# A change to a kernel

A Trainium2 kernel in Tile. Each change is traced through the code before it is run; then its result is given, and at the end why.

## The inputs

From the reference program:

~~~python
D_MODEL = 2048
BATCH = 1
SEQ = 256
DEPTH = 1
D_MIX = D_MODEL
ATTN_WIDTH = D_MIX // 2
SSM_WIDTH = D_MIX - ATTN_WIDTH
DIFF_HEAD_DIM = 64
N_DIFF_HEADS = ATTN_WIDTH // (2 * DIFF_HEAD_DIM)
SSM_GROUP = 16
N_SSM_GROUPS = SSM_WIDTH // SSM_GROUP
SSM_STATE = 64
D_FF = ((8 * D_MODEL) // 3 + 255) // 256 * 256
Q_BLOCK = 128
DT_MIN = 1e-3
DT_MAX = 1e-1
LN_EPS = 1e-5
RMS_EPS = 1e-5
DEEPNORM_ALPHA = (2 * DEPTH) ** 0.25
DEEPNORM_BETA = (8 * DEPTH) ** -0.25
FFN_RES_WEIGHT = 0.5
N_SUBLAYERS = 3
IN_COLS = 3 * ATTN_WIDTH + SSM_WIDTH
kernel_name = 'hymba_style_diffattn_s5_macaron_deepnorm_adaln'
~~~

The reference program's inputs, by name, type and shape:

~~~text
x: float32 [1, 256, 2048]
c: float32 [1, 2048]
w_cond: float32 [1, 2048, 18432]
b_cond: float32 [1, 18432]
ffn1_w1: float32 [1, 2048, 5632]
ffn1_w3: float32 [1, 2048, 5632]
ffn1_w2: float32 [1, 5632, 2048]
w_in: float32 [1, 2048, 4096]
lambda_q1: float32 [1, 64]
lambda_k1: float32 [1, 64]
lambda_q2: float32 [1, 64]
lambda_k2: float32 [1, 64]
subln_g: float32 [1, 128]
ssm_a_re: float32 [1, 64, 64]
ssm_a_im: float32 [1, 64, 64]
ssm_log_dt: float32 [1, 64]
ssm_b_re: float32 [1, 64, 64, 16]
ssm_b_im: float32 [1, 64, 64, 16]
ssm_c_re: float32 [1, 64, 16, 64]
ssm_c_im: float32 [1, 64, 16, 64]
ssm_d: float32 [1, 1024]
glu_w: float32 [1, 1024, 1024]
glu_b: float32 [1, 1024]
w_out: float32 [1, 2048, 2048]
ffn2_w1: float32 [1, 2048, 5632]
ffn2_w3: float32 [1, 2048, 5632]
ffn2_w2: float32 [1, 5632, 2048]
ln_g: float32 [1, 3, 2048]
ln_b: float32 [1, 3, 2048]
~~~

## The kernel

This version passes the check below. Parts that the changes do not touch are left out, as marked.

~~~python
import math
from contextlib import ExitStack
import numpy as np
import concourse.bass as bass
import concourse.tile as tile
from concourse import mybir
from concourse.masks import make_identity
F32 = mybir.dt.float32
F32R = mybir.dt.float32r
I32 = mybir.dt.int32
AF = mybir.ActivationFunctionType
ALU = mybir.AluOpType
AX = mybir.AxisListType
D = 2048
T = 256
F = 5632
NK = D // 128
NF = F // 128
ALPHA = 2.0 ** 0.25
EPS = 1e-5
LAMBDA_INIT = 0.8 - 0.6 * math.exp(0.0)
PIECES = ((0, 16), (16, 16), (32, 12))
NH = 8
NG = 32
NSLAB = 12
GVB = 4
CH = 1024
# ... lines 28 to 34 stand in the diff
R_MX = (0.6, 1.0)
R_F2 = (1.0, 0.4)
R_SW = 72
AFF = (1, 66)
O_AT = (61, 69)
H_AT = 21
AV_AT = (57, 65)
S5_AT = 17
S5_STEP = 4
LOAD_X = 222
Z_AT = (230, 234)
MAGIC = 12582912.0
NEG = -1.0e30
class Later:
    def __init__(self, engine):
        self.engine, self.ops = engine, []
    def __getattr__(self, name):
        def call(out, *a, **k):
# ... lines 53 to 55 left out
            self.ops.append((0.07 + n / 960.0, lambda: getattr(self.engine, name)(out, *a, **k)))
# ... lines 57 to 60 left out
class Job:
    def __init__(self, mm, src, post=None, hold=False):
        self.mm, self.src, self.hold = mm, src, hold
        self.pre, self.post = [], [post] if post else []
def tile_layer(tc, A, out):
    nc = tc.nc
    V, S, PE, SP, GP = nc.vector, nc.scalar, nc.tensor, nc.sync, nc.gpsimd
    with ExitStack() as ctx:
        sb = ctx.enter_context(tc.tile_pool(name="sb", bufs=1))
        ring = ctx.enter_context(tc.tile_pool(name="ring", bufs=2))
        gvp = ctx.enter_context(tc.tile_pool(name="gvp", bufs=2))
        tmp = ctx.enter_context(tc.tile_pool(name="tmp", bufs=2))
# ... lines 73 to 75 left out
        def psum():
            return psp.tile([128, 512], F32, tag="ps", name="ps")
        def slab(name, dt=F32):
            return sb.tile([128, D], dt, tag="slab", name=name, bufs=NSLAB)
        def small(shape, name, bufs=2, dt=F32, tag=None):
            return tmp.tile(shape, dt, tag=tag or name, name=name, bufs=bufs)
        def w1(shape, name):
            return small(shape, name, 5, tag="w1")
        def w2(shape, name):
            return small(shape, name, 3, tag="w2")
# ... lines 86 to 94 left out
        ones = sb.tile([128, 1], F32, tag="ones", name="ones")
        V.memset(ones, 1.0)
# ... lines 97 to 101 left out
        shapes = dict(cT=(NK,), bcT=(9, NK), lngT=(3, NK), lnbT=(3, NK), s5a=(3, NG), s5d=(8,), glub=(8,), sublng=(1,))
        sizes = {k: int(np.prod(v)) for k, v in shapes.items()}
        cst = sb.tile([128, sum(sizes.values())], F32, tag="cst", name="cst")
        SP.dma_start(cst, A["cst"])
        view, o = {}, 0
        for k, v in shapes.items():
            x = cst[:, o:o + sizes[k]]
            view[k] = x.rearrange("p (a b) -> p a b", a=v[0]) if len(v) == 2 else x
            o += sizes[k]
        cT, bcT, lngT, lnbT, s5a, s5d, glub, sublng = (view[k] for k in shapes)
        lamv = w1([128, 4, 64], "lamv")
        SP.dma_start(lamv, A["lamv"].rearrange("(o a) b -> o a b", o=1).to_broadcast([128, 4, 64]))
        sc = sb.tile([128, NK], F32, tag="sc", name="sc")
        S.activation(sc, cT, AF.Silu)
        lam = sb.tile([128, 1], F32, tag="lam", name="lam")
        growD = dram.tile([3, D], F32, tag="growD", name="growD")
        scrA = dram.tile([8, 128, 1024], F32, tag="scrA", name="scrA")
        scrB = dram.tile([8, 128, D], F32, tag="scrB", name="scrB")
        KD = dram.tile([8, 128, 128], F32, tag="KD", name="KD")
        sD = dram.tile([1024, 4, 64], F32, tag="sD", name="sD")
# ... lines 122 to 133 stand in the diff
                rows = A["w_cond"][kt * 128:(kt + 1) * 128]
                if kind == "p":
                    SP.dma_start(t.rearrange("p (b x) -> p b x", b=2), rows[:, blk * D:(blk + 2) * D]
                                 .rearrange("p (b q x) -> p b q x", b=2, q=4)[:, :, i, :])
                else:
                    SP.dma_start(t, rows[:, blk * D + i * 1024:blk * D + (i + 1) * 1024])
                gv_tiles[n] = t
                gv_n["load"] += 1
        def gv_step():
            n = gv_n["done"]
            gv_load(n + GVB)
# ... lines 145 to 164 stand in the diff
                def finish():
                    p, gs, bt = P.pop("p"), GS[blk][:, ks], BT[blk][:, ks]
                    V.scalar_tensor_tensor(out=gs, in0=p[:, 4:8], scalar=1.0, in1=bcT[:, blk + 1, ks],
                                           op0=ALU.add, op1=ALU.add)
                    if blk == 0:
                        V.tensor_tensor(bt, p[:, 0:4], bcT[:, blk, ks], op=ALU.add)
                    else:
                        sub = blk // 3 - 1
                        V.tensor_tensor(bt, lnbT[:, sub, ks], gs, op=ALU.mult)
                        V.tensor_tensor(bt, bt, bcT[:, blk, ks], op=ALU.add)
                        V.tensor_tensor(bt, bt, p[:, 0:4], op=ALU.add)
                        V.tensor_tensor(gs, gs, lngT[:, sub, ks], op=ALU.mult)
                    st["ready", blk, i] = True
                    if ("xT", blk, i) in st:
                        modulate(blk, i)
# ... lines 180 to 182 left out
            sub = blk // 3
            def gate(q):
                def go():
                    p = psum()[0:1, :]
                    PE.matmul(p, ones, a[:, (q % 2) * 512:(q % 2 + 1) * 512], start=True, stop=False,
                              skip_group_check=True)
                    for j in range(4):
                        PE.matmul(p[:, j * 128:(j + 1) * 128], bcT[:, blk, 4 * q + j:4 * q + j + 1], ident,
                                  start=False, stop=j == 3, skip_group_check=True)
                    g = w2([1, 512], "grow")
                    V.tensor_scalar(g, p, 1.0, 1.0 if sub == 1 else 0.5, op0=ALU.add, op1=ALU.mult)
                    GP.dma_start(growD[sub:sub + 1, q * 512:(q + 1) * 512], g)
                    if q == 3:
                        st["ready", blk] = True
# ... lines 197 to 199 left out
        def modulate(blk, q):
            x = st.pop(("xT", blk, q))
            for k in range(4 * q, 4 * q + 4):
                put(kx(st["U"][0], k), kx(st["U"][1], k), x[:, (k % 4) * T:(k % 4 + 1) * T],
                    GS[blk][:, k:k + 1], BT[blk][:, k:k + 1], k % 2)
        pending = []
        def gv_later(n, f):
            pending.append(f)
# ... lines 208 to 211 left out
            stream.later(n, go)
        def gv_until(*key):
            while key not in st:
                if pending:
                    pending.pop(0)()
                else:
                    gv_step()
        def drain():
            st["gv_credit"] += st["gv_rate"]
            while st["gv_credit"] >= 1.0:
                st["gv_credit"] -= 1.0
                if gv_n["done"] < len(gv_order):
                    gv_step()
            st["s5_credit"] = min(st["s5_credit"], st["s5_rate"]) + st["s5_rate"]
            while bg5 and st["s5_credit"] > 0.0:
                cost, f = bg5.pop(0)
                f()
                st["s5_credit"] -= cost
        def drain_s5():
            while bg5:
                bg5.pop(0)[1]()
# ... lines 233 to 237 left out
        def pslab(name):
            return st["ph"].tile([128, D], F32, tag="pslab", name=name)
        def vexp(V, o, x, take, n=NG):
# ... lines 241 to 285 left out
        def cmul(V, ore, oim, ar, ai, br, bi, t1, t2, conj_im=False):
# ... lines 287 to 295 left out
        def s5_prep():
# ... lines 297 to 300 left out
            dt, mag, cs, sn, lr, li, kr, ki, u, v, r4, c4, s4, q1, q2, q3, q4 = (p2() for _ in range(17))
            W = {}
# ... lines 303 to 343 left out
            def quarter(q):
                def load():
# ... lines 346 to 348 left out
            def quarter_ops(q):
                g0 = 8 * q
                def go():
                    B = [v3(W["f"][1][:, 1280:1792], i) for i in range(4)]
# ... lines 353 to 366 left out
            def pads(b):
                def go():
                    X = W["X"][b % 2].rearrange("p (r g j e h) -> p r g j e h", r=2, g=4, j=4, e=2)
# ... lines 370 to 381 left out
            def mats(b):
                def go():
                    X, Fb, est = W["X"][b % 2], W["f"][b % 2], W["est"]
                    for r in range(2):
# ... lines 386 to 389 left out
                        S.copy(est[:, r * 512:(r + 1) * 512], p)
                    S.dma_start(scrA[b, :, 0:1024], est)
                    S.dma_start(scrB[b, :, 0:1280], Fb[:, 0:1280])
                    pk = psum()
                    for g in range(4):
                        for r in range(2):
                            PE.matmul(pk[32 * g:32 * g + 32, 0:128],
# ... lines 397 to 399 left out
                    ks = small([128, 128], "ks", 2)
                    S.copy(ks, pk[:, 0:128])
# ... lines 402 to 404 left out
            def tables(hf):
                g0 = 16 * hf
                def go():
                    if hf == 0:
                        for k in ("a", "b", "f", "X", "est", "dI", "c0"):
                            W.pop(k)
                        W["cs"], W["rt"] = slab("tabc"), slab("tabr")
                    x = W["cs"].rearrange("p (r g c) -> p r g c", r=2, c=64)
# ... lines 413 to 428 left out
                    def store():
                        d = scrB[4 * hf:4 * hf + 4, :, 1280:2048].rearrange("b p (r x) -> p b r x", r=3)
                        for r in range(3):
                            src = W["cs"][:, r * 1024:(r + 1) * 1024] if r < 2 else W["rt"][:, 0:1024]
                            GP.dma_start(d[:, :, r, :], src.rearrange("p (b x) -> p b x", b=4))
                        if hf == 1:
                            W.clear()
# ... lines 436 to 444 left out
                if q < 3:
                    rest += [(0.1, quarter(q + 1)), wait(4.0)]
            rest += [(0.0, tables(0)), wait(3.0), (0.0, tables(1))]
            return first, rest
        def lam_prep():
            pr = w1([128, 2, 64], "lampr")
            V.tensor_tensor(pr, lamv[:, 0:4:2, :], lamv[:, 1:4:2, :], op=ALU.mult)
            sm, ex = small([128, 2], "lams", 1), small([128, 2], "lame", 1)
            V.tensor_reduce(sm, pr, axis=AX.X, op=ALU.add)
            vexp(V, ex, sm, cells(w1([128, 256], "lamc")), 2)
            V.tensor_tensor(lam, ex[:, 0:1], ex[:, 1:2], op=ALU.subtract)
            V.tensor_scalar(lam, lam, LAMBDA_INIT, None, op0=ALU.add)
        class Stream:
            def __init__(self):
# ... lines 459 to 465 stand in the diff
                self.q += jobs
            def load_to(self, k):
                while self.ld < min(k, len(self.q), self.limit):
                    t = ring.tile([128, CH], F32, tag="raw", name="raw", bufs=RAW)
                    src = self.q[self.ld].src
# ... lines 471 to 492 stand in the diff
                    for f in self.due.pop(self.done, []):
                        f()
                    self.done += 1
                    if not j.hold:
                        self.split_to(self.done + AHEAD)
                        drain()
            def flush(self):
                while self.due:
                    for f in self.due.pop(min(self.due)):
                        f()
        stream = Stream()
        def pairs(name):
            return [slab(name + "h", F32R) for _ in range(2)], [slab(name + "l", F32R) for _ in range(2)]
        def kx(tiles, k, t0=0, t1=T):
            return tiles[k // 8][:, (k % 8) * T + t0:(k % 8) * T + t1]
        def put(hi, lo, src, scale, bias, on_act=0):
            f = w1([128, T], "uf")
            S.activation(f, src, AF.Identity, scale=scale, bias=bias)
            if on_act:
                S.copy(hi, f)
            else:
                V.tensor_copy(hi, f)
            V.tensor_tensor(lo, f, hi.bitcast(F32), op=ALU.subtract)
        mid = {}
        def between(k):
            if k in mid:
                mid.pop(k)()
        def form_a(p, hi, lo, UH, UL, k0, first, last):
            for k in range(8):
                w = hi[:, k * 128:(k + 1) * 128]
                PE.matmul(p, w, kx(UH, k0 + k), start=first and k == 0, stop=False)
                PE.matmul(p, w, kx(UL, k0 + k), start=False, stop=False)
            for k in range(8):
                PE.matmul(p, lo[:, k * 128:(k + 1) * 128], kx(UH, k0 + k), start=False, stop=last and k == 7)
        def form_b1(p, hi, lo, AH, AL, k0, t, first, last, c0=0, c1=512):
            ts = slice(t * 128, t * 128 + 128)
            p = p[:, 0:c1 - c0]
            for i in range(2):
                w = hi[:, i * 512 + c0:i * 512 + c1]
                PE.matmul(p, kx(AH, k0 + i, ts.start, ts.stop), w, start=first and i == 0, stop=False, skip_group_check=True)
                PE.matmul(p, kx(AL, k0 + i, ts.start, ts.stop), w, start=False, stop=False, skip_group_check=True)
            for i in range(2):
                PE.matmul(p, kx(AH, k0 + i, ts.start, ts.stop), lo[:, i * 512 + c0:i * 512 + c1],
                          start=False, stop=last and i == 1, skip_group_check=True)
        def form_b(pd, hi, lo, AH, AL, k0, first, last):
            for t, p in enumerate(pd):
                if isinstance(p, tuple):
                    for i in range(2):
                        form_b1(p[i], hi, lo, AH, AL, k0, t, first, last, 256 * i, 256 * i + 256)
                else:
                    form_b1(p, hi, lo, AH, AL, k0, t, first, last)
        def last_block(B, ops, db, sub):
            held = []
            def mk(k0, first, last, src):
                def mm(hi, lo):
                    form_b1(B["pd"][0], hi, lo, *ops(), k0, 0, first, last)
                    held.append((hi, lo, k0))
                    if not last:
                        return
                    residual(0, db, B["pd"][0])
                    ln_token(sub, 0)
                    for j, p in enumerate(B["pd"][1]):
# ... lines 555 to 561 stand in the diff
                return Job(mm, src, hold=True)
            return mk
# ... lines 564 to 582 stand in the diff
            V.bn_aggr(mv, st["st"][t])
            ve, rs = small([128, 1], "ve"), small([128, 1], "rs")
            V.tensor_scalar(ve, mv[:, 1:2], EPS, None, op0=ALU.add)
            sd = small([128, 1], "sd1")
            S.activation(sd, ve, AF.Sqrt)
# ... lines 588 to 609 stand in the diff
            cs = slice(h * 1024, (h + 1) * 1024)
            for x, n in zip(st["gb"], ("lng", "lnb")):
                SP.dma_start(x[:, cs], A[n][sub:sub + 1, cs].to_broadcast([128, 1024]))
# ... lines 613 to 619 stand in the diff
                        ps[k2] = psum()
                    for i in range(2):
                        PE.transpose(ps[k2][:, i * 256 + t * 128:i * 256 + (t + 1) * 128],
                                     st["Y"][t][:, (2 * k2 + i) * 128:(2 * k2 + i + 1) * 128], ident)
                    if t == 1:
                        then(k2, ps[k2])
        def turn_mod(blk):
            def then(k2, p):
                for i in range(2):
                    k = 2 * k2 + i
                    put(kx(st["U"][0], k), kx(st["U"][1], k), p[:, i * T:(i + 1) * T],
                        GS[blk][:, k:k + 1], BT[blk][:, k:k + 1], i)
            return then
        def affine(t, q, last):
            def go():
                gb, bb = st["gb"]
                cs = slice(q * 1024, (q + 1) * 1024)
                Y = st["X"][t][:, cs]
                V.tensor_tensor(Y, Y, gb[:, cs], op=ALU.mult)
                def add():
                    V.tensor_tensor(Y, Y, bb[:, cs], op=ALU.add)
                    if last:
                        st.pop("gb")
# ... lines 643 to 657 stand in the diff
                    if first and ms[0] == 0:
                        B["ko", f] = psum()
                    for a, x in enumerate(ms):
                        p = B["ko", f][:, x * 256:(x + 1) * 256]
                        for k in range(n):
                            between(k0 + k)
                            w = hi[:, (a * n + k) * 128:(a * n + k + 1) * 128]
                            PE.matmul(p, w, kx(st["U"][0], k0 + k), start=first and k == 0 and x == 0, stop=False,
                                      skip_group_check=True)
                            PE.matmul(p, w, kx(st["U"][1], k0 + k), start=False, stop=False, skip_group_check=True)
                    for a, x in enumerate(ms):
                        p = B["ko", f][:, x * 256:(x + 1) * 256]
                        for k in range(n):
                            PE.matmul(p, lo[:, (a * n + k) * 128:(a * n + k + 1) * 128], kx(st["U"][0], k0 + k),
# ... lines 672 to 690 stand in the diff
                else:
                    src = w13[f, m, :, k0 * 128:k1 * 128]
                return Job(mm, src, post if m != 0 else None)
            def up_post(p, slot):
                if slot == 0:
                    st["H"] = pairs("H")
                s, h = w1([128, T], "sg"), w1([128, T], "h")
                hh, hl = kx(st["H"][0], slot), kx(st["H"][1], slot)
                S.activation(s, p[:, 0:256], AF.Silu)
                def mul():
                    V.tensor_tensor(h, s, p[:, 256:512], op=ALU.mult)
                    stream.later(1, hi)
                def hi():
                    S.copy(hh, h)
                    stream.later(1, lo)
                def lo():
                    V.tensor_tensor(hl, h, hh.bitcast(F32), op=ALU.subtract)
                stream.later(1, mul)
            def mk_up(ft, m, h, slot):
                def mm(hi, lo):
                    if m == 0 and h == 0:
                        B["ps"] = psum()
                    form_a(B["ps"][:, m * 256:(m + 1) * 256], hi, lo, *st["U"], 8 * h, h == 0, h == 1)
                def post():
                    up_post(B["ps"], slot)
                return Job(mm, halves(w13[ft, m], h), post if m and h else None)
            def mk_down(pi, db, c, nch, f):
                def mm(hi, lo):
                    if c == 0:
                        B["pd"] = [psum(), (psum(), psum()) if pi == 2 and db == 3 else psum()]
                    form_b(B["pd"], hi, lo, *st["H"], c * 2, c == 0, c == nch - 1)
                def post():
                    cs = slice(db * 512, (db + 1) * 512)
                    if pi == 0 and db == 0:
                        st["Y"] = [slab("Y"), slab("Y")]
                    for t in range(2):
                        p, y = B["pd"][t], st["Y"][t][:, cs]
                        if pi == 0:
                            S.copy(y, p)
                        elif pi == 1:
                            V.tensor_tensor(y, p, y, op=ALU.add)
                        else:
                            residual(t, db, p)
                src = halves(w2[db, f // 4], f // 2 % 2)
                if pi == 2 and db == 3:
                    B["n"] = nch
                    if c >= nch - 4:
                        return tail(c * 2, c == 0, c == nch - 1, src)
                return Job(mm, src, post if c == nch - 1 else None)
            def load_gate():
                gv_until("ready", blk + 2)
                st["G"] = pslab("G")
                GP.dma_start(st["G"], growD[blk // 3:blk // 3 + 1, :].to_broadcast([128, D]))
            def z(t):
                def go():
                    Y, X = st["Y"][t], st["X"][t]
                    V.tensor_tensor(Y, Y, st["G"], op=ALU.mult)
                    stream.later(1, lambda: V.scalar_tensor_tensor(out=Y, in0=X, scalar=ALPHA, in1=Y,
                                                                   op0=ALU.mult, op1=ALU.add))
                    if t == 1:
# ... lines 751 to 766 stand in the diff
            jobs[LOAD_X + 4].post.append(load_gate)
            for t in range(2):
                jobs[Z_AT[t]].post.append(z(t))
            return jobs
        def mixer():
            jobs = []
            M = {}
            def chain(*fs):
                def go(i=0):
                    if fs[i]:
                        fs[i]()
                    if i + 1 < len(fs):
                        stream.later(1, lambda: go(i + 1))
                return go
            def mk_s(t, hf):
                def mm(hi, lo):
                    if hf == 0 and t % 2 == 0:
                        M["ps", t // 2] = psum()
                    M["pt"] = p = M["ps", t // 2][:, (t % 2) * T:(t % 2 + 1) * T]
                    for k in range(8):
                        between(8 * hf + k)
                        w = hi[:, k * 128:(k + 1) * 128]
                        PE.matmul(p, w, kx(st["U"][0], 8 * hf + k), start=hf == 0 and k == 0 and t % 2 == 0,
                                  stop=False, skip_group_check=True)
                        PE.matmul(p, w, kx(st["U"][1], 8 * hf + k), start=False, stop=False, skip_group_check=True)
                    for k in range(8):
                        PE.matmul(p, lo[:, k * 128:(k + 1) * 128], kx(st["U"][0], 8 * hf + k), start=False,
                                  stop=hf == 1 and k == 7, skip_group_check=True)
                def post():
                    s = w1([128, 4, 64], "sT")
                    S.copy(s, M["pt"].rearrange("p (c i) -> p i c", i=4))
                    if t % 2:
                        M.pop(("ps", t // 2))
                    S.dma_start(sD[t * 128:(t + 1) * 128], s)
                    if t % 4 == 3:
                        h = t // 4
                        if h == 0:
                            M["U4"] = slab("U4")
# ... lines 805 to 809 left out
                return Job(mm, halves(A["win_a"][t], hf), post if hf else None)
            def mk_qk(h, which, hf):
                def mm(hi, lo):
                    if hf == 0:
                        M["ps"] = psum()
                    form_a(M["ps"][:, 0:256], hi, lo, *st["U"], 8 * hf, hf == 0, hf == 1)
                def post():
                    if h == 0:
                        M[which] = slab(which)
                    S.copy(M[which][:, h * T:(h + 1) * T], M["ps"][:, 0:256])
                return Job(mm, halves(A["win_a"][8 + 2 * h + (which == "k")], hf), post if hf else None)
            def mk_v(db, c):
                def mm(hi, lo):
                    if c == 0:
                        M["pd"] = [psum(), psum()]
                    form_b(M["pd"], hi, lo, *st["U"], c * 2, c == 0, c == 7)
                def post():
                    if db == 0:
                        M["v"] = slab("v")
                    for t in range(2):
                        S.copy(M["v"][:, t * 1024 + db * 512:t * 1024 + (db + 1) * 512], M["pd"][t])
                return Job(mm, halves(A["win_v"][db, c // 2], c % 2), post if c == 7 else None)
# ... lines 832 to 845 left out
            def s5_batch(b):
                X = {}
# ... lines 848 to 915 left out
            def g_hi(i):
                def go():
                    if i == 0:
                        M["gh"], M["gl"] = [slab("gh", F32R)], [slab("gl", F32R)]
                    cs = slice(i * 1024, (i + 1) * 1024)
                    S.copy(M["gh"][0][:, cs], M["g"][:, cs])
                return go
            def g_lo(i):
                def go():
                    cs = slice(i * 1024, (i + 1) * 1024)
                    V.tensor_tensor(M["gl"][0][:, cs], M["g"][:, cs], M["gh"][0][:, cs].bitcast(F32), op=ALU.subtract)
                return go
            def head(h):
                X = {}
                parts = (slice(0, 128), slice(128, 384))
# ... lines 931 to 961 left out
                def scale():
# ... lines 963 to 1000 left out
                    V.tensor_scalar(X["ve"], M["ssq"][:, 2 * h0:2 * h1], 1.0 / 128.0, EPS, op0=ALU.mult, op1=ALU.add)
# ... lines 1002 to 1008 left out
            def o_norm(h0, h1, base):
                def go():
                    rs = M["rs", base]
# ... lines 1012 to 1016 left out
            def o_turn(h0, h1):
                def go():
# ... lines 1019 to 1026 left out
                    if h1 == NH:
                        M.pop("v")
                return go
            def mk_glu(j):
                def mm(hi, lo):
                    M["ps"] = psum()
                    form_a(M["ps"][:, 0:256], hi, lo, M["gh"], M["gl"], 0, True, True)
                def post():
                    s, h = w1([128, T], "sg"), w1([128, T], "h")
                    if j == 0:
                        M["AH"], M["AL"] = pairs("A")
                    hh, hl = kx(M["AH"], 8 + j), kx(M["AL"], 8 + j)
                    S.activation(s, M["ps"][:, 0:256], AF.Sigmoid, bias=glub[:, j:j + 1])
                    stream.later(1, lambda: V.tensor_tensor(h, s, M["g"][:, j * T:(j + 1) * T], op=ALU.mult))
                    stream.later(2, lambda: S.copy(hh, h))
                    stream.later(3, lambda: V.tensor_tensor(hl, h, hh.bitcast(F32), op=ALU.subtract))
                return Job(mm, halves(A["gluw"][j // 2], j % 2), post)
# ... lines 1044 to 1046 left out
            def mk_o(db, i):
                c = order[i]
                def mm(hi, lo):
                    if i == 0:
                        M["pd"] = [psum(), (psum(), psum()) if db == 3 else psum()]
                    form_b(M["pd"], hi, lo, M["AH"], M["AL"], c * 2, i == 0, i == 7)
                def post():
                    for t in range(2):
                        residual(t, db, M["pd"][t])
                src = halves(A["wout"][db, c // 2], c % 2)
                if db == 3 and i >= 4:
                    return tail(c * 2, False, i == 7, src)
                return Job(mm, src, post if i == 7 else None)
            def load_gate():
                gv_until("ready", 5)
                st["G"] = slab("G")
                GP.dma_start(st["G"], growD[1:2, :].to_broadcast([128, D]))
                st["Y"] = st.pop("X")
                for t in range(2):
                    S.mul(st["Y"][t], st["Y"][t], ALPHA)
            def start_U():
                st.pop("U")
            g08 = small([128, 1], "g08", 1)
            V.tensor_scalar(g08, sublng, 1.0 - LAMBDA_INIT, None, op0=ALU.mult)
            jobs += [mk_s(t, hf) for hf in range(2) for t in range(8)]
            for h in range(NH):
                jobs += [mk_qk(h, w, hf) for w in "qk" for hf in range(2)]
            jobs += [mk_v(db, c) for db in range(2) for c in range(8)]
            jobs += [mk_glu(j) for j in range(8)]
            jobs += [mk_o(db, c) for db in range(4) for c in range(8)]
            for b in range(8):
                if b < 2:
                    jobs[8 + b].pre.append(s5_load(b))
                jobs[S5_AT + S5_STEP * b].pre.append(s5_batch(b))
            e = S5_AT + S5_STEP * 7 + 6
            jobs[e].post.append(load_y)
            jobs[e + 2].post.append(chain(*(gelu(range(2 * i, 2 * i + 2)) for i in range(4)), g_hi(0), g_lo(0), g_hi(1), g_lo(1)))
            for h in range(NH):
                weigh, av = head(h)
                jobs[H_AT + 4 * h].pre.append(weigh)
                jobs[AV_AT[h // 4] + h % 4].pre.append(av)
            jobs[64].post.append(start_U)
            jobs[O_AT[0]].post.append(chain(*o_scale(0, 4), o_norm(0, 4, 0), None, o_turn(0, 2), o_turn(2, 4)))
            jobs[O_AT[1]].post.append(chain(*o_scale(4, 8), o_norm(4, 6, 4), o_norm(6, 8, 4), o_turn(4, 6), None, o_turn(6, 8)))
            jobs[76].post.append(load_gate)
# ... lines 1092 to 1100 stand in the diff
        xT = [slab("xT"), slab("xT")]
        def load_xT(q):
            st["xT", 0, q] = x = xT[q // 2][:, (q % 2) * 1024:(q % 2 + 1) * 1024]
# ... lines 1104 to 1110 stand in the diff
            for h in range(2):
                stream.later(j + 4 * h, lambda h=h: load_affine(sub, new, h))
# ... lines 1113 to 1131 stand in the diff
        def load_x(t, h):
            def go():
                if t == h == 0:
                    st["X"] = [slab("X"), slab("X")]
                cs = slice(h * 1024, (h + 1) * 1024)
                SP.dma_start(st["X"][t][:, cs], A["x"][t * 128:(t + 1) * 128, cs])
            return go
        for i in range(4):
# ... lines 1140 to 1146 stand in the diff
        st["X"] = st["Y"]
        st["U"] = pairs("U")
        turn(range(2), turn_mod(3))
        mid[2] = lambda: turn((2,), turn_mod(3))
        mid[4] = lambda: turn((3,), turn_mod(3))
        for i in range(4):
            stream.later(1 + i, lambda i=i: turn((4 + i,), turn_mod(3)))
        affines(0, slab, AFF[0])
        new_stats()
        st["gv_rate"] = R_MX[0]
        stream.run(R_SW)
        st["gv_rate"] = R_MX[1]
        stream.run(104 - R_SW)
        stream.flush()
# ... lines 1161 to 1163 left out
        st["X"] = st["Y"]
        st["U"] = pairs("U")
        xT = slab("xT")
        def kept(k2, p):
            q = k2 // 2
            S.copy(xT[:, (k2 % 4) * 512:(k2 % 4 + 1) * 512], p)
            if k2 % 2:
                st["xT", 6, q] = xT[:, (q % 2) * 1024:(q % 2 + 1) * 1024]
# ... lines 1172 to 1176 left out
        for i in range(4):
            stream.later(2 + i, lambda i=i: turn((4 + i,), kept))
        affines(1, pslab, AFF[1])
        new_stats()
        st["gv_rate"] = R_F2[0]
        stream.run(32)
        st["gv_rate"] = R_F2[1]
        stream.run(len(parts[2]) - 32 - 24)
        for h in range(2):
            stream.later(2 + 4 * h, lambda h=h: load_affine(2, slab, h))
        stream.run(24)
        stream.flush()
def layout(inp):
# ... lines 1190 to 1193 left out
    o["xT"] = x.T.reshape(NK, 128, T).transpose(1, 0, 2)
    o["cT"] = a["c"][0].reshape(NK, 128).T
    o["w_cond"] = a["w_cond"][0]
    o["bcT"] = a["b_cond"][0].reshape(9, NK, 128).transpose(2, 0, 1)
    o["lng"], o["lnb"] = a["ln_g"][0], a["ln_b"][0]
    o["lngT"] = a["ln_g"][0].reshape(3, NK, 128).transpose(2, 0, 1)
    o["lnbT"] = a["ln_b"][0].reshape(3, NK, 128).transpose(2, 0, 1)
    for i in (1, 2):
        up = [a[f"ffn{i}_w{j}"][0].reshape(NK, 128, NF, 128).transpose(2, 1, 0, 3) for j in (1, 3)]
        o[f"f{i}w13"] = np.stack(up, 1).reshape(NF, 2, 128, D)
        o[f"f{i}w2"] = (a[f"ffn{i}_w2"][0].reshape(NF // 4, 4, 128, 4, 512).transpose(3, 0, 2, 1, 4)
                        .reshape(4, NF // 4, 128, D))
    def cols(w):
        return w.reshape(-1, 128, w.shape[1] // 128, 128).transpose(2, 1, 0, 3)
    def blocks(w):
        return (w.reshape(-1, 4, 128, w.shape[1] // 512, 512).transpose(3, 0, 2, 1, 4)
                .reshape(w.shape[1] // 512, -1, 128, D))
    w = a["w_in"][0]
    q, k, s = (cols(w[:, i:i + 1024]) for i in (0, 1024, 3072))
    o["win_a"] = np.concatenate([s, np.stack([q, k], 1).reshape(16, 128, NK, 128)]).reshape(24, 128, D)
# ... lines 1214 to 1242 left out
~~~

## The check

Each version is built for the chip and then run in the instruction-level simulator with its race detector on. The run must end, and the outputs must be finite and agree with the reference within bounds. A version can fail by a data race, a semaphore race, a deadlock, NaN or inf, wrong values, a read of memory that it has not written, or a refusal by the build. The simulator fills memory that was never written with NaN and refuses most reads of bytes that still belong to an earlier tile. Tile gives a tile its slot at its first write; tiles of one tag take their slots in the order in which the code first writes them, while other ready work may be reordered; a deadlock over slots is found when the kernel is built. The race detector takes semaphore waits and drains, with what follows from them, as order. Queue order serves between TensorE's matmuls and transposes, except in the row-tile case below; on another engine it does not order a compute instruction's write after an earlier compute instruction's read, whatever the distance. It also counts as data races, when nothing orders them, two engines on one PSUM bank and 32-partition quadrant, reads included; two matmuls from different row tiles of one tiling mode into one bank and quadrant; and two Pool instructions in which different Q7 cores both read or both write the same 16 partitions, the cores being counted from each operand's start partition. A wait on an engine's compute instruction covers its earlier compute instructions. Most reads of SBUF or PSUM bytes last written under another tensor's name are refused, padding included.

## Change 1, to the kernel above

~~~diff
--- before.py
+++ after.py
@@ -28,7 +28,9 @@
 DL = 2
 RAW = 4
 AHEAD = 4
-KOP = (0, 4, 8, 12)
+KEEP = ((16, 17, 18, 19), (0, 4, 8, 12))
+KPE = 10
+G0 = 0.9
 UNITS = ([("p", 0, q) for q in range(4)] + [("g", 2, h) for h in range(2)] + [("p", 3, q) for q in range(4)]
          + [("g", 5, h) for h in range(2)] + [("p", 6, q) for q in range(4)] + [("g", 8, h) for h in range(2)])
 R_F1 = (0.5, 0.95, 0.5)
@@ -122,12 +124,12 @@
         yD = dram.tile([1024, 4, 64], F32, tag="yD", name="yD")
         st = {"gv_rate": 0.0, "s5_rate": 0.0, "gv_credit": 0.0, "s5_credit": 0.0}
         gv_order = [(u, kt) for u in UNITS for kt in range(NK)]
-        gv_tiles, gv_n = {}, {"load": 0, "done": 0}
+        gv_tiles, gv_n = {}, {"load": 0, "done": 0, "cap": NK}
         bg5 = []
         GS = {b: small([128, NK], f"gs{b}", 1) for b in (0, 3, 6)}
         BT = {b: small([128, NK], f"bt{b}", 1) for b in (0, 3, 6)}
         def gv_load(k):
-            while gv_n["load"] < min(k, len(gv_order)):
+            while gv_n["load"] < min(k, len(gv_order), gv_n["cap"]):
                 n = gv_n["load"]
                 (kind, blk, i), kt = gv_order[n]
                 t = gvp.tile([128, 1024], F32, tag="gv", name="gv", bufs=GVB)
@@ -145,20 +147,40 @@
             gv_n["done"] += 1
             t = gv_tiles.pop(n)
             u, kt = gv_order[n]
+            w = 1024
+            if n < NK and kt >= KPE:
+                w = 512
+                if kt == KPE:
+                    st["p0"] = psum()
+                for j in range(4, 8):
+                    PE.matmul(st["p0"][:, j:j + 1], t[:, j * 128:(j + 1) * 128], sc[:, kt:kt + 1],
+                              start=kt == KPE and j == 4, stop=False, skip_group_check=True)
+                if kt == NK - 2:
+                    first_sum(range(4, 8))
             if kt == 0:
                 st["acc"] = gvp.tile([128, 1024], F32, tag="acc", name="acc")
                 V.tensor_scalar(st["acc"], t, sc[:, 0:1], None, op0=ALU.mult)
                 return
-            V.scalar_tensor_tensor(out=st["acc"], in0=t, scalar=sc[:, kt:kt + 1], in1=st["acc"],
-                                   op0=ALU.mult, op1=ALU.add)
+            a = st["acc"][:, 0:w]
+            V.scalar_tensor_tensor(out=a, in0=t[:, 0:w], scalar=sc[:, kt:kt + 1], in1=a, op0=ALU.mult, op1=ALU.add)
             if kt == NK - 1:
                 gv_end(u, st.pop("acc"))
+        def first_sum(js):
+            for j in js:
+                PE.matmul(st["p0"][:, j:j + 1], st["acc"][:, j * 128:(j + 1) * 128], ones, start=False, stop=j == 3,
+                          skip_group_check=True)
         def gv_end(u, a):
             kind, blk, i = u
             if kind == "p":
                 ks = slice(4 * i, 4 * i + 4)
                 P = {}
                 def total():
+                    if (blk, i) == (0, 0):
+                        st["acc"] = a
+                        first_sum(range(4))
+                        P["p"] = st.pop("p0")
+                        st.pop("acc")
+                        return
                     P["p"] = psum()
                     for j in range(8):
                         PE.matmul(P["p"][:, j:j + 1], a[:, j * 128:(j + 1) * 128], ones, start=True, stop=True)
@@ -459,7 +481,7 @@
                 self.jobs, self.q, self.raws, self.parts = [], [], {}, {}
                 self.ld = self.sp = self.done = 0
                 self.limit = 10 ** 6
-                self.due = {}
+                self.due, self.owed = {}, []
             def later(self, n, f):
                 self.due.setdefault(self.done + n, []).append(f)
             def add(self, jobs):
@@ -471,22 +493,29 @@
                     SP.dma_start(t if len(src.shape) == 2 else t.rearrange("p (a b) -> p a b", a=src.shape[1]), src)
                     self.raws[self.ld] = t
                     self.ld += 1
-            def split_to(self, k):
+            def split_to(self, k, whole=True):
                 while self.sp < min(k, len(self.q), self.limit):
                     self.load_to(self.sp + 1)
                     raw = self.raws.pop(self.sp)
                     hi = ring.tile([128, CH], F32R, tag="hi", name="hi", bufs=AHEAD)
                     lo = ring.tile([128, CH], F32R, tag="lo", name="lo", bufs=AHEAD)
                     S.copy(hi, raw)
-                    V.tensor_tensor(lo, raw, hi.bitcast(F32), op=ALU.subtract)
+                    self.owed.append((lo, raw, hi))
+                    if whole:
+                        self.pay()
                     self.parts[self.sp] = (hi, lo)
                     self.sp += 1
                     self.load_to(self.sp + RAW)
+            def pay(self):
+                for lo, raw, hi in self.owed:
+                    V.tensor_tensor(lo, raw, hi.bitcast(F32), op=ALU.subtract)
+                self.owed.clear()
             def run(self, n):
                 for _ in range(n):
                     j = self.q[self.done]
                     for f in j.pre:
                         f()
+                    self.pay()
                     j.mm(*self.parts.pop(self.done))
                     for f in j.post:
                         f()
@@ -555,7 +584,7 @@
                         for i, (h, l, k) in enumerate(held):
                             form_b1(p, h, l, *ops(), k, 1, False, i == len(held) - 1, 256 * j, 256 * j + 256)
                         if j == 1:
-                            stream.split_to(stream.done + 2)
+                            stream.split_to(stream.done + 2, False)
                         residual(1, db, p, 256 * j, 256 * j + 256)
                     held.clear()
                     ln_token(sub, 1)
@@ -564,19 +593,19 @@
         def halves(w, h):
             return w[:, h * CH:(h + 1) * CH]
         def newton(o, sd, ve, q):
+            V.tensor_scalar(ve, ve, -0.5, None, op0=ALU.mult)
             V.reciprocal(o, sd)
             V.tensor_tensor(q, o, o, op=ALU.mult)
             V.tensor_tensor(q, q, ve, op=ALU.mult)
-            V.tensor_scalar(q, q, -0.5, 1.5, op0=ALU.mult, op1=ALU.add)
-            V.tensor_tensor(o, o, q, op=ALU.mult)
+            V.scalar_tensor_tensor(out=o, in0=q, scalar=1.5, in1=o, op0=ALU.add, op1=ALU.mult)
         def residual(t, db, p, c0=0, c1=512):
             cs = slice(db * 512 + c0, db * 512 + c1)
             Y = st["Y"][t]
             r = w2([128, 512], "r")[:, 0:c1 - c0]
             V.tensor_tensor(r, p[:, 0:c1 - c0], st["G"][:, cs], op=ALU.mult)
             V.tensor_tensor(Y[:, cs], r, Y[:, cs], op=ALU.add)
-            if c1 == 512:
-                V.bn_stats(st["st"][t][:, db, :], Y[:, db * 512:(db + 1) * 512])
+            for c in range(cs.start, cs.stop, 256):
+                V.bn_stats(st["st"][t][:, c // 256, :], Y[:, c:c + 256])
         def ln_token(sub, t):
             Y = st["Y"][t]
             mv = small([128, 2], "mv")
@@ -588,22 +617,27 @@
             newton(rs, sd, ve, small([128, 1], "q1"))
             if sub == 2:
                 gb, bb = st["gb"]
-                for q in range(2):
-                    cs = slice(q * 1024, (q + 1) * 1024)
+                w = 512 if t else 1024
+                for c in range(0, D, w):
+                    cs = slice(c, c + w)
                     V.scalar_tensor_tensor(out=Y[:, cs], in0=Y[:, cs], scalar=mv[:, 0:1], in1=gb[:, cs],
                                            op0=ALU.subtract, op1=ALU.mult)
                     V.scalar_tensor_tensor(out=Y[:, cs], in0=Y[:, cs], scalar=rs, in1=bb[:, cs],
                                            op0=ALU.mult, op1=ALU.add)
                     SP.dma_start(out[t * 128:(t + 1) * 128, cs], Y[:, cs])
                 return
+            if t == 0:
+                nm = small([128, 1], "nm")
+                V.scalar_tensor_tensor(out=nm, in0=mv[:, 0:1], scalar=-1.0, in1=rs, op0=ALU.mult, op1=ALU.mult)
             def normalise(q):
                 cs = slice(q * 512, (q + 1) * 512)
-                V.tensor_scalar(Y[:, cs], Y[:, cs], mv[:, 0:1], rs, op0=ALU.subtract, op1=ALU.mult)
-            for q in range(4):
-                if t and q:
-                    st["norm", q] = lambda q=q: normalise(q)
+                if t == 0:
+                    S.activation(Y[:, cs], Y[:, cs], AF.Identity, scale=rs, bias=nm)
                 else:
-                    normalise(q)
+                    V.tensor_scalar(Y[:, cs], Y[:, cs], mv[:, 0:1], rs, op0=ALU.subtract, op1=ALU.mult)
+            normalise(0)
+            for q in range(1, 4):
+                st["norm", q, t] = lambda q=q: normalise(q)
         def load_affine(sub, new, h):
             if h == 0:
                 st["gb"] = new("gb"), new("bb")
@@ -613,7 +647,8 @@
         def turn(ks, then):
             ps = {}
             for k2 in ks:
-                st.pop(("norm", k2 // 2), lambda: None)()
+                for t in range(2):
+                    st.pop(("norm", k2 // 2, t), lambda: None)()
             for t in range(2):
                 for k2 in ks:
                     if t == 0:
@@ -643,15 +678,15 @@
                 stream.later(1, add)
             return go
         def new_stats():
-            st["st"] = [small([128, 4, 6], f"st{t}", 1) for t in range(2)]
-        def ffn(w13, w2, blk, PASSES):
+            st["st"] = [small([128, 8, 6], f"st{t}", 1) for t in range(2)]
+        def ffn(w13, w2, blk, passes, tiles, kept):
             jobs = []
             B = {}
             def mk_ko(i, f, m):
-                k0, k1 = PASSES[i]
-                keep = f in KOP
+                k0, k1 = passes[i]
+                keep = f in kept
                 first = i == 0 or not keep
-                last = i == len(PASSES) - 1 or not keep
+                last = i == len(passes) - 1 or not keep
                 n = k1 - k0
                 def mm(hi, lo):
                     ms = (0, 1) if m is None else (m,)
@@ -672,19 +707,19 @@
                                       start=False, stop=last and k == n - 1, skip_group_check=True)
                 def post():
                     if keep:
-                        if i == len(PASSES) - 1:
+                        if i == len(passes) - 1 and f < 16:
                             up_post(B["ko", f], f)
                         return
                     p = B["ko", f]
-                    n = [x for x in range(16) if x not in KOP].index(f)
+                    n = [x for x in range(tiles) if x not in kept].index(f)
                     if i == 0 and n % 4 == 0:
-                        B["sum", n // 4] = slab("kosum") if n // 4 == 2 else pslab("kosum")
+                        B["sum", n // 4] = pslab("kosum") if n // 4 < 2 else slab("kosum")
                     a = B["sum", n // 4][:, n % 4 * 512:(n % 4 + 1) * 512]
                     if i == 0:
                         S.copy(a, p)
                     else:
                         V.tensor_tensor(a, p, a, op=ALU.add)
-                    if i == len(PASSES) - 1:
+                    if i == len(passes) - 1:
                         stream.later(1, lambda: up_post(a, f))
                 if m is None:
                     src = w13[f, :, :, k0 * 128:k1 * 128].rearrange("m p x -> p m x")
@@ -751,16 +786,20 @@
                         st.pop("X")
                 return go
             tail = last_block(B, lambda: st["H"], 3, blk // 3)
-            for i, (k0, k1) in enumerate(PASSES):
+            for i, (k0, k1) in enumerate(passes):
                 n = len(jobs)
-                for f in range(16):
+                for f in range(tiles):
                     jobs += [mk_ko(i, f, m) for m in ((None,) if k1 - k0 == 4 else (0, 1))]
                 jobs[n].pre.append(lambda k0=k0, k1=k1: [gv_until("ready", blk, q) for q in range(k0 // 4, k1 // 4)])
             for pi, (f0, nf) in enumerate(PIECES):
-                for s in range(16 if pi == 0 else 0, nf):
+                n = len(jobs)
+                for s in range(max(0, min(tiles - f0, nf)), nf):
                     for m in range(2):
                         for h in range(2):
                             jobs.append(mk_up(f0 + s, m, h, s))
+                if pi == 1:
+                    for s in range(tiles - f0):
+                        jobs[n + s].pre.append(lambda s=s: up_post(B["ko", 16 + s], s))
                 for db in range(4):
                     for c in range(nf // 2):
                         jobs.append(mk_down(pi, db, c, nf // 2, f0 + 2 * c))
@@ -1092,9 +1131,8 @@
             return jobs
         open_phase("ph0")
         fill, rest = s5_prep()
-        lam_prep()
-        parts = [ffn(A["f1w13"], A["f1w2"], 0, [(4 * q, 4 * q + 4) for q in range(4)]), mixer(),
-                 ffn(A["f2w13"], A["f2w2"], 6, [(0, 8), (8, 16)])]
+        parts = [ffn(A["f1w13"], A["f1w2"], 0, [(4 * q, 4 * q + 4) for q in range(4)], 20, KEEP[0]), mixer(),
+                 ffn(A["f2w13"], A["f2w2"], 6, [(0, 8), (8, 16)], 16, KEEP[1])]
         for p in parts:
             stream.add(p)
         st["U"] = pairs("U")
@@ -1104,7 +1142,7 @@
             SP.dma_start(x.rearrange("p (k t) -> p k t", t=T), A["xT"][:, 4 * q:4 * q + 4, :])
         def steps(n):
             for _ in range(n):
-                if gv_n["done"] % NK == 8 and gv_n["done"] < 64:
+                if gv_n["done"] % NK == 8 and NK < gv_n["done"] < 64:
                     load_xT(gv_n["done"] // NK)
                 gv_step()
         def affines(sub, new, j):
@@ -1113,19 +1151,22 @@
                 for t in range(2):
                     stream.later(j + 4 * h + 3 + 2 * t, affine(t, h, h and t))
         stream.limit = 0
-        steps(NK)
-        stream.limit = 10 ** 6
-        stream.load_to(RAW)
+        for n in range(NK):
+            gv_step()
+            if n + GVB == NK:
+                load_xT(0)
+                stream.limit = 10 ** 6
+                stream.load_to(RAW)
+        stream.split_to(1, False)
         stream.flush()
-        steps(2)
+        gv_n["cap"] = len(gv_order)
+        stream.pay()
         stream.split_to(AHEAD)
-        for i in range(64):
-            n = 18 + (i + 1) * 14 // 12 if i < 12 else 32 + i - 11
-            n = min(n, 64)
+        for i in range(80):
+            n = min(64, NK + math.ceil((i + 1) * G0))
             stream.q[i].post.append(lambda n=n: steps(n - gv_n["done"]))
-        stream.run(48)
-        xT.clear()
-        stream.run(16)
+        stream.q[2].post.append(lam_prep)
+        stream.run(80)
         bg5.extend(fill)
         bg5.extend(rest)
         new_stats()
@@ -1140,7 +1181,7 @@
             stream.q[LOAD_X + i].post.append(load_x(i // 2, i % 2))
         st["gv_rate"], st["s5_rate"] = R_F1[:2]
         stream.q[LOAD_X].post.insert(0, lambda: (drain_s5(), st.update(gv_rate=R_F1[2])))
-        stream.run(len(parts[0]) - 64)
+        stream.run(len(parts[0]) - 80)
         stream.flush()
         gv_until("ready", 3, 3)
         open_phase("ph1")
~~~

### Trace

1. The diff in order, without judgement.
- Constants: `KOP` becomes `KEEP`; `KPE` and `G0` are new.
- `gv_n["cap"]` limits `gv_load`.
- `gv_step`: for unit 0, kt 10 to 15, columns 512:1024 go to PE in PSUM tile `p0`; `first_sum` adds `acc`.
- `total` has a special case for (0,0).
- `Stream`: `owed`, `pay`, and `split_to(k, whole)`; `last_block` uses `False`.
- `newton` is rearranged. `bn_stats` runs per 256 columns into `[128, 8, 6]`.
- `ln_token`: 512-wide output stores for t=1, tile `nm`, token 0 normalised on ScalarE, and all q>0 deferred under `("norm", q, t)`.
- `ffn`: `tiles` and `kept`; 20 tiles in part 0, with 16..19 kept in PSUM until piece 1.
- `lam_prep` moves to job 2. The start-up order changes, `xT.clear()` goes, and 80 jobs replace 64.

2. `p0`. At kt=10, j=4, `start=True`; j=5..7 use `start=False`. The PSUM skill page says `first_mm` clears bits over the whole bank in the written quadrants, and a clear bit means overwrite. Each output has 128 partitions, so columns 5..7 overwrite at kt=10 and accumulate at 11..15. Columns 0..3 have clear bits when `first_sum(range(4))` first writes them, so they overwrite too. The tile has its own bank and no second start.

3. Is anything counted twice or lost? VectorE covers all 1024 columns for kt 0..9 and only 0:512 for 10..15. PE covers 512:1024 for 10..15. At kt=14 `first_sum(range(4, 8))` adds `acc[:, 512:1024]`, final since kt=9, and kt=15 adds its product. Columns 0..3 come from the full `acc` in `total`. All terms appear once. Only column 3 gets `stop=True`; that page measures `last_mm` as having no effect, and `skip_group_check=True` is set.

4. Could `st["acc"] = a` in `total` overwrite the accumulator of unit 1? Sixteen `gv_step` calls end at kt=15, `gv_end` receives the popped `acc`, and `stream.flush()` runs the due list before any step 16. No live `acc` exists then. The body of `gv_later` is partly left out, but its printed end is `stream.later(n, go)`, which flush serves.

5. The cap. Step n=12 asks for min(16, 288, 16), so all 16 are loaded, then `load_xT(0)`. Steps 13..15 load nothing new. After the cap is lifted, step 16 loads 16..19 with four `gv` slots, before popping 16. `load_xT` fires at 24, 40 and 56, before units end at 32, 48 and 64. Targets: job 16 gives 16+ceil(15.3)=32, job 34 gives 48, job 53 gives 64; passes begin at 20, 40 and 60. `finish` thus finds `xT` present, and `gv_until` can run pending work.

6. `owed`. `split_to(1, False)` writes hi 0 and then `load_to(5)` asks for a fifth `raw` with four slots. It needs raw 0 released, which needs the subtraction emitted in `pay`. Does that subtraction need anything behind raw 4? Its inputs are raw 0 and hi 0. Flush work between them uses `xT` and constants loaded earlier. No cycle.

7. `owed` in `last_block`: at last job d the four held pairs fill hi and lo; the split point is d+1. `split_to(d+2, False)` comes after the j=1 matmuls, the last readers of those tiles, so hi d+1 gets a slot. `run` calls `self.pay()` before `j.mm(...)`, so lo d+1 is written before its read. SP loads emitted meanwhile do not depend on the blocked raw load and may be reordered past it.

8. Job arithmetic. Part 0 has 4*20=80 accumulation jobs, 32 downs, then ups for slots 4..15, 12*4=48: 160, formerly 64+32+64=160. So 222, 230 and 234 keep their meaning. Piece 2: `min(20-32, 12)` clips to 0, all 12 slots. Part 2 with tiles=16 has no pre-jobs in piece 1.

9. Kept banks 16..19 live from pass 0 to jobs 112..115. Non-kept tiles, `P["p"]` and `pd` share the rest; the pool's count is left out. Taking eight banks, four remain: `pd` two, one `P`, one for each short S5 tile, which is copied before the next is needed. `up_post` at pre of n+s writes H slots 0..3 in jobs 112..118; the first down is at 160. Slot 0 makes new `H` after all old downs.

10. `kosum`: 16 non-kept tiles give four sums, two `pslab` and two `slab`. Slabs at H's start: U 4, kosum 2, H 4 = 10, under `NSLAB`. Kosum's last reads are at jobs 76 and 77, Y's first write at 87. Would removing `xT.clear()` pin two slabs? If Python references held tiles, the old `B["ko", f]`, never popped for 12 tiles beside four kept, would exceed eight banks; so release follows accessors. S5 slab use is mostly left out, but it now starts at 80.

11. `w1`, five slots. `lamv` holds one until job 2; only `put` uses the others before then. For `up_post` one per job, at the product: s_j, s_{j-1}, h_{j-1}, h_{j-2}, h_{j-3} = 5, and the oldest drains independently. `lam` is first needed by the mixer.

12. `newton`: ve' = -ve/2, q = -ve·o²/2, o = (q+1.5)·o, the same formula. `sd` reads ve before the new write and Tile orders that. Other callers stand in omitted lines.

13. LayerNorm: 512 columns give two `bn_stats`, 256 give one, so all eight entries are filled before `bn_aggr`. `nm = -mean·rs`, and Identity gives (Y-mean)·rs. Deferred q=1 is popped by k2=2, q=2 by 4 (later 1), q=3 by 6 (later 3). Affine half 0 starts at later 4 and half 1 at 8, both after. The added small tiles cost about 256 bytes.

14. Forecast. The riskiest new access is the read of `p0[:, 0:8]`, closed by the bank-wide clear at kt=10 and single coverage per column. Next come the early `raw` load, closed by `pay`'s independence, and the slab count, closed by kosum ending before Y. No fault was met; residual doubt is in omitted S5 and pool lines.

Verdict before the run: it passes the check (chance of passing: 82 in 100).

### Result

The version deadlocked.

~~~text
DeadlockException: Deadlock detected!
Tile raw_4168 (needed by I-4169, InstDMACopy from kernel.py::493) is waiting for a slot of tag 'raw' (without tag= or offset=, a tile's tag is its name) of pool 'ring' (bufs=4); all of that tag's slots are held by raw_3958, raw_3999, raw_4060, raw_4108.
Tile h_4067 (needed by I-4161, InstTensorTensor from kernel.py::736) is waiting for a slot of tag 'w1' of pool 'tmp' (bufs=5); all of that tag's slots are held by h_3968, h_4029, sg_4066, sg_4122, sg_4149.
If the tiles on a line above must be live at the same time, raise bufs= for their tag or give some of them another tag.
  line 1280, in kernel: with tile.TileContext(nc) as tc:
~~~

## Trying a fix

`h_4067` waits in `mul` of `up_post`; `raw_4168` waits at the weight load. The change adds `up_post` for slots 0 to 3 before jobs 112 to 115, while `mk_up` already posts slot 4 after job 115. `sg_4122` and `sg_4149` lie 27 numbers apart: two tiles, one activation, 24 matmuls. The due list of job 115 runs `mul` of slot 2, `hi` of slot 1, `lo` of slot 0. At that `mul`, `h_3968`, `h_4029`, `sg_4066`, `sg_4122` and `sg_4149` are live, so `h_4067` is a sixth tile for five slots. The VectorE work traced behind it, including the raw subtraction, likely stays blocked. Step 11 left out slot 4. The repair can space the added calls. Two jobs apart needs no extra memory and leaves slot 0 after the old downs.

~~~diff
--- before.py
+++ after.py
@@ -800,5 +800,5 @@
                 if pi == 1:
                     for s in range(tiles - f0):
-                        jobs[n + s].pre.append(lambda s=s: up_post(B["ko", 16 + s], s))
+                        jobs[n + 2 * s].pre.append(lambda s=s: up_post(B["ko", 16 + s], s))
                 for db in range(4):
                     for c in range(nf // 2):
~~~

The added calls now precede jobs 112, 114, 116 and 118, between the ordinary posts at 115 and 119. Counting `sg` and `h` through the due lists of jobs 112 to 119 gives at most four live `w1` tiles there, one fewer than the slots. Kept banks last until job 119 at most, while the up jobs need little PSUM; the first down is still job 160. Left-out S5 lines and later slab use could hide a second fault, which keeps the forecast moderate. Chance of passing: 72 in 100.

The patched version deadlocked.

~~~text
DeadlockException: Deadlock detected!
Tile raw_9085 (needed by I-9086, InstDMACopy from kernel.py::493) is waiting for a slot of tag 'raw' (without tag= or offset=, a tile's tag is its name) of pool 'ring' (bufs=4); all of that tag's slots are held by raw_8898, raw_8926, raw_8956, raw_8980.
If the tiles on a line above must be live at the same time, raise bufs= for their tag or give some of them another tag.
  line 1280, in kernel: with tile.TileContext(nc) as tc:
~~~

### A second try, on top of the first

The first fault is gone: no `w1` tile waits, and a second fault behind it shows. Line 493 is the load in `load_to`. The 105 numbers from `raw_8980` to `raw_9085` fit the end of a `last_block`, whose four held jobs skip `split_to`; the count puts it at the end of the first `ffn`. At last job d the four named raws are d+1 to d+4. `split_to(stream.done + 2, False)` copies d+1 to `hi`, but leaves the subtraction in `owed`, then loads a fifth raw. `pay` comes only in the next `run`, after the flush, `gv_until` and turns. Likely SP loads of that work queue behind the blocked one while VectorE waits for them. The `whole=False` path set this off. The load must follow `pay`, which keeps the postponement.

~~~diff
--- before.py
+++ after.py
@@ -506,9 +506,11 @@
                     self.parts[self.sp] = (hi, lo)
                     self.sp += 1
-                    self.load_to(self.sp + RAW)
+                    if whole:
+                        self.load_to(self.sp + RAW)
             def pay(self):
                 for lo, raw, hi in self.owed:
                     V.tensor_tensor(lo, raw, hi.bitcast(F32), op=ALU.subtract)
                 self.owed.clear()
+                self.load_to(self.sp + RAW)
             def run(self, n):
                 for _ in range(n):
~~~

Every raw load is now traced after the subtraction that frees its slot, both in `last_block` and in the start-up call `split_to(1, False)`. On the ordinary path `pay` finds the load count already at `sp + RAW`, so its new call adds nothing. No tile or byte is added, and the four loaded raws still feed the next jobs. Slab, PSUM or value faults in the mixer and second `ffn`, which rest partly on left-out lines, may still follow. Chance of passing: 77 in 100.

The patched version passed the check.

The run confirms that both deadlocks are gone and the outputs are right; the patched version was not run on a chip. The patch cures both faults. It gives up an early load after an unpaid split and keeps `B["ko", 17]` to `B["ko", 19]` longer. "between the ordinary posts at 115 and 119" fits only 116 and 118: 112 and 114 come before. "The load must follow `pay`" is too strict as a general rule: the start-up call `split_to(1, False)` also traced its load before `pay`, and both deadlocked builds got past it. What waited behind the raw load at the end of the first `ffn` stays a guess that partly rests on left-out lines.

## Why change 1 failed

Two rules decide, both from the code and the messages. A tag cannot hold more live tiles than its `bufs`, and where the engine's order is fixed as written, as by `tc.manual_schedule()` in this kernel, a release that is traced behind a blocked first write on its engine cannot be counted on to come first. In the first message the `lo` of slot 0 had not been moved ahead of the `mul` of slot 2.

The second fault is of the same kind over `raw`: a load traced ahead of the instruction that frees its slot deadlocks when that instruction cannot come before work that waits behind the load. With the `w1` fault gone, the load in `split_to` still stood ahead of the subtraction in `pay`, with the work between two `run` calls in the middle.

Before the change the ordinary up tiles of piece 1 called `up_post` once in four jobs, and no kept tile added a call there. `split_to` always emitted the subtraction before the next load.

On a chip. The build stops while the instructions are being ordered, so no program exists and nothing reaches a chip.

The trace in hindsight. Step 11 went wrong: "For `up_post` one per job, at the product: s_j, s_{j-1}, h_{j-1}, h_{j-2}, h_{j-3} = 5, and the oldest drains independently."

It assumed a single source of `up_post`. The line `Job(mm, halves(w13[ft, m], h), post if m and h else None)` fires on the fourth job of each up tile. For the first of them that is n+3, the job whose `pre` handles s=3. It also let the oldest `h` drain by itself, although the due list keeps append order. Writing out jobs 112 to 115 would have shown both.

Step 9 named those four jobs and slots but counted only banks and H. It also ended the kept banks one job early: `mul` still reads the bank in the due list of job n+s+1, so they last to jobs 113 to 116. Step 14 left out `w1`, although step 11 had left that tag no spare slot, and it called the early `raw` load closed, which does not hold for the one in `last_block`.

Step 7 went wrong too: "SP loads emitted meanwhile do not depend on the blocked raw load and may be reordered past it." Under `tc.manual_schedule()` in this kernel SP's order is fixed as written, so they may not be reordered past it. The step should have listed what stands between the early load and the next `pay`. The patched version needs no such list, since the load follows the subtraction.

To carry over. When a change adds calls to a helper whose tiles live across jobs, list every caller per job and count the tag's live tiles at each first write in emitted order. Where the tiles already live fill `bufs`, the release that the write needs is traced behind it; if that release is on the same engine, do not count on its coming first. When a change postpones a freeing instruction, either postpone with it the write that needs the slot, or show that nothing that must come before the freeing instruction waits behind that write.
